# Transformer layer with biased attention, memory attention, gated convolution and output residual

A Trainium2 kernel in Tile, and a series of changes to it. Each change is traced through the code, then its result is given.

The kernel builds a list of `Step` objects and `run_steps` walks it: iteration i issues the loads of step i + 6, the in-place weight subtractions of step i, the split of step i + 2, then the matmuls of step i, its `post` calls, and the tasks placed by `at_step`, `after` and `task`. Large products go through `pair`, which forms seven block products P1 to P7 per pair of weight column blocks, each from triples of `F32R` matmuls over high and low parts. Activations live in the slots s0 to s13 of pool `big`, weights in the 12 tiles of `ring`, and intermediate rows in the 12 tiles of `cel`; projections are spilled to DRAM and brought back by `fetch` for attention. Each `Engine` wrapper keeps the instructions of its engine in code order, and Tile adds the waits between engines and for slots.

## The inputs

The reference program's inputs, by name, type and shape:

~~~text
x: float32 [1, 512, 2048]
mem: float32 [1, 256, 2048]
norm_g: float32 [1, 2048]
w_in: float32 [1, 2048, 13312]
b_gate: float32 [1, 3, 2048]
conv_w: float32 [1, 3, 512]
q_norm_g: float32 [1, 128]
k_norm_g: float32 [1, 128]
rel_table: float32 [1, 513, 8]
mem_norm_g: float32 [1, 2048]
w_mem_kv: float32 [1, 2048, 1024]
mq_norm_g: float32 [1, 128]
mk_norm_g: float32 [1, 128]
w_branch_a: float32 [1, 512, 2048]
w_branch_b: float32 [1, 1024, 2048]
w_branch_m: float32 [1, 512, 2048]
w_out: float32 [1, 2048, 2048]
~~~

## The kernel

This version passes the check below.

~~~python
import heapq
from contextlib import ExitStack
import numpy as np
import concourse.bass as bass
import concourse.tile as tile
from concourse import mybir
from concourse.masks import make_identity
from concourse._compat import with_exitstack
F32 = mybir.dt.float32
F32R = mybir.dt.float32r
AF = mybir.ActivationFunctionType
ALU = mybir.AluOpType
AX = mybir.AxisListType
PSUM = bass.MemoryType.PSUM
P = 128
D = 2048
S = 512
MEM = 256
NK = D // P
NT = S // P
NMT = MEM // P
DH = 128
HB = 8
HM = 4
KB = 2
EPS = 1e-6
NEG = -1.0e30
ZLEN = 639
A_B, A_C, A_X, A_Z = 0, 512, 1024, 1536
C_Q, C_K, C_V, C_BZ = 2048, 3072, 4096, 5120
C_MQ, C_MZ = 6144, 6656
G_A, G_B, G_M = 7168, 9216, 11264
class Engine:
    def __init__(self, tc, engine):
        self.tc, self.engine, self.last = tc, engine, None
    def __getattr__(self, op):
        def call(*args, **kwargs):
            ins = getattr(self.engine, op)(*args, **kwargs)
            if self.last is not None:
                dep = mybir.DependencyInfo(mybir.DependencyClass.NoSync, mybir.DependencyReason.DATA)
                self.tc.add_manual_dep(ins.ins, self.last, dep, reason="in order")
            self.last = ins.ins.name
            return ins
        return call
class Step:
    def __init__(self, mm, split=None):
        self.mm, self.split = mm, split
        self.loads, self.adds, self.post = [], [], []
@with_exitstack
def trunk_layer(ctx: ExitStack, tc, x, mem, gx, gm, w_in, w_kv, bg, cw, hg, relz, w_a, w_b, w_m, w_o, out):
    nc = tc.nc
    PE, ACT, DVE = Engine(tc, nc.tensor), Engine(tc, nc.scalar), Engine(tc, nc.vector)
    POOL, SP = Engine(tc, nc.gpsimd), Engine(tc, nc.sync)
    cst = ctx.enter_context(tc.tile_pool(name="cst", bufs=1))
    big = ctx.enter_context(tc.tile_pool(name="big", bufs=1))
    ring = ctx.enter_context(tc.tile_pool(name="ring", bufs=12))
    wst = ctx.enter_context(tc.tile_pool(name="wst", bufs=3))
    cel = ctx.enter_context(tc.tile_pool(name="cel", bufs=12))
    two = ctx.enter_context(tc.tile_pool(name="two", bufs=2))
    sml = ctx.enter_context(tc.tile_pool(name="sml", bufs=3))
    psp = ctx.enter_context(tc.tile_pool(name="psp", bufs=8, space=PSUM))
    dram = ctx.enter_context(tc.tile_pool(name="dram", bufs=1, space=bass.MemoryType.DRAM))
    ident = cst.tile([P, P], F32, name="ident")
    make_identity(nc, ident)
    mhalf = cst.tile([P, 8], F32, name="mhalf")
    DVE.memset(mhalf, -0.5)
    gm_sb = cst.tile([P, NK], F32, name="gm_sb")
    gx_sb = cst.tile([P, NK], F32, name="gx_sb")
    cw_sb = cst.tile([P, 3, 4], F32, name="cw_sb")
    hg_sb = cst.tile([P, 4], F32, name="hg_sb")
    qg = cst.tile([P, 4], F32, name="qg")
    junk = cst.tile([P, S], F32, name="junk")
    rm = [cst.tile([P, 1], F32, name=f"rm{t}") for t in range(NMT)]
    def slot(i, name, shape=(P, 4, S), dtype=F32):
        return big.tile(list(shape), dtype, tag=f"s{i}", name=name)
    def cell(name, shape=(P, S)):
        return cel.tile(list(shape), F32, tag="c", name=name)
    def raw_tile(name, shape=(P, KB, S)):
        return ring.tile(list(shape), F32, tag="raw", name=name)
    def bank(name, shape=(P, S)):
        return psp.tile(list(shape), F32, tag="ps", name=name)
    steps, later, todo, at = [], [], [], {}
    clock, seq, budget = [0], [0], [0.0]
    LOAD, SPLIT, TASK = 6, 2, 1.35
    def after(n, fn):
        seq[0] += 1
        heapq.heappush(later, (clock[0] + n, seq[0], fn))
    def at_step(i, fn):
        at.setdefault(i, []).append(fn)
    def task(cost, fn):
        todo.append((cost, fn))
    def run_steps():
        for i in range(-LOAD, len(steps)):
            clock[0] = i
            if i + LOAD < len(steps):
                for fn in steps[i + LOAD].loads:
                    fn()
            if i >= 0:
                for fn in steps[i].adds:
                    fn()
            if 0 <= i + SPLIT < len(steps) and steps[i + SPLIT].split:
                steps[i + SPLIT].split()
            if i >= 0:
                steps[i].mm()
                for fn in steps[i].post:
                    fn()
            for fn in at.pop(i, []):
                fn()
            while later and later[0][0] <= i:
                heapq.heappop(later)[2]()
            budget[0] = min(budget[0] + TASK, TASK)
            while todo and budget[0] > 0:
                cost, fn = todo.pop(0)
                budget[0] -= cost
                fn()
        flush()
    def flush():
        while later or todo:
            if later:
                clock[0] = max(clock[0], later[0][0])
                heapq.heappop(later)[2]()
            else:
                todo.pop(0)[1]()
    def rstd_of(ss, n, scale, name, r=None):
        v = sml.tile([P, n], F32, tag="rv", name=f"v_{name}")
        DVE.tensor_scalar(v, ss, scale, EPS, ALU.mult, ALU.add)
        if r is None:
            r = sml.tile([P, n], F32, tag="rr", name=f"r_{name}")
        POOL.tensor_tensor(r, v, mhalf[:, :n], op=ALU.pow)
        t = sml.tile([P, n], F32, tag="rt", name=f"t_{name}")
        DVE.tensor_mul(t, r, r)
        DVE.tensor_mul(t, t, v)
        DVE.tensor_scalar(t, t, -0.5, 1.5, ALU.mult, ALU.add)
        DVE.tensor_mul(r, r, t)
        return r
    def squares(xt, name):
        ss4 = sml.tile([P, 4], F32, tag="ss4", name=f"ss4_{name}")
        for j in range(4):
            ACT.activation(junk, xt[:, j, :], AF.Square, accum_out=ss4[:, j:j + 1])
        return ss4
    def row_rstd(ss4, name, r=None):
        ss = sml.tile([P, 1], F32, tag="ss", name=f"ss_{name}")
        DVE.tensor_reduce(ss, ss4, axis=AX.X, op=ALU.add)
        return rstd_of(ss, 1, 1.0 / D, name, r)
    def split(hi, lo, f):
        ACT.copy(hi, f)
        DVE.tensor_tensor(lo, f, hi.bitcast(F32), op=ALU.subtract)
    def split_w(raw, name):
        hi = wst.tile([P, KB, S], F32R, tag="whi", name=f"whi_{name}")
        lo = wst.tile([P, KB, S], F32R, tag="wlo", name=f"wlo_{name}")
        split(hi, lo, raw)
        return hi, lo
    def load(src, name):
        raw = raw_tile(f"raw_{name}")
        SP.dma_start(raw, src.rearrange("(k p) n -> p k n", p=P))
        return raw
    def products(banks, w, acts, first, last, cont=False):
        whi, wlo = w
        for kk in range(KB):
            for t, ps in enumerate(banks):
                hi, lo = acts(kk, t)
                for i, (l, r) in enumerate(((hi, whi), (hi, wlo), (lo, whi))):
                    PE.matmul(ps, l, r[:, kk, :], start=first and kk == 0 and i == 0,
                              stop=last and kk == KB - 1 and i == 2, skip_group_check=cont)
    def slab(name, src, nk, act, nt, done):
        state = {}
        n = nk // KB
        for c in range(n):
            def do_load(c=c):
                state["raw", c] = load(src[c * KB * P:(c + 1) * KB * P, :], f"{name}_{c}")
            def do_split(c=c):
                state["w", c] = split_w(state["raw", c], f"{name}_{c}")
            def mm(c=c):
                if c == 0:
                    state["ps"] = [bank(f"ps_{name}_{t}") for t in range(nt)]
                products(state["ps"], state["w", c], lambda kk, t: act(c * KB + kk, t), c == 0, c == n - 1)
            st = Step(mm, do_split)
            st.loads.append(do_load)
            if c == n - 1:
                st.post.append(lambda: [done(t, state["ps"][t]) for t in range(nt)])
            steps.append(st)
    ORDER = ("P1", "P5", "P6", "P3", "P7", "P2", "P4")
    LEFT = {"P1": "A11", "P5": "S1", "P6": "S2", "P3": "S4", "P7": "S3", "P2": "A12", "P4": "A22"}
    def pair(name, left, w, done, bias=None):
        n = NK // 2 // KB
        s0 = len(steps)
        raw, ps, cs, st8 = {}, {}, {}, {}
        def loader(b, kh, nh, c):
            def fn():
                raw[b, c] = load(w(kh, nh, c), f"{name}_{b}{c}")
            return fn
        def sub(dst, a, b, c):
            return lambda: DVE.tensor_tensor(raw[dst, c], raw[a, c], raw[b, c], op=ALU.subtract)
        source = {"P1": "11", "P5": "11", "P6": "11", "P3": "22", "P7": "12", "P2": "21", "P4": "21"}
        key = {"P1": "X", "P5": "Z", "P6": "Y", "P3": "Z", "P7": "Y", "P2": "V", "P4": "Y"}
        def bias_of(i):
            return st8["bias"][:, i, :]
        def evac(p):
            b = ps[key[p]]
            new = lambda what: [cell(f"{what}_{name}{t}") for t in range(2)]
            if p == "P1":
                if bias is None:
                    cs["a"] = cs["b"] = new("pa")
                    for t in range(2):
                        ACT.copy(cs["a"][t], b[t])
                else:
                    cs["a"], cs["b"] = new("pa"), new("pb")
                    for t in range(2):
                        DVE.tensor_tensor(cs["a"][t], b[t], bias_of(0), op=ALU.add)
                        DVE.tensor_tensor(cs["b"][t], b[t], bias_of(1), op=ALU.add)
            if p == "P5":
                cs["f"] = new("pf")
                for t in range(2):
                    DVE.tensor_tensor(cs["f"][t], b[t], cs["b"][t], op=ALU.add)
            if p == "P6":
                cs["e"] = new("pe") if bias is None else cs["b"]
                for t in range(2):
                    DVE.tensor_tensor(cs["e"][t], b[t], cs["b"][t], op=ALU.add)
            if p == "P3":
                for t in range(2):
                    DVE.tensor_tensor(cs["e"][t], b[t], cs["e"][t], op=ALU.add)
                done(1, 0, cs["e"])
            if p == "P7":
                for t in range(2):
                    DVE.tensor_tensor(cs["f"][t], b[t], cs["f"][t], op=ALU.add)
                done(1, 2, cs["f"])
            if p == "P2":
                cs["g"] = new("pg")
                for t in range(2):
                    DVE.tensor_tensor(cs["g"][t], b[t], cs["a"][t], op=ALU.add)
                done(0, 0, cs["g"])
            if p == "P4":
                for t in range(2):
                    DVE.tensor_tensor(cs["a"][t], b[t], cs["a"][t], op=ALU.add)
                done(0, 2, cs["a"])
        for p in ORDER:
            for c in range(n):
                def do_split(p=p, c=c):
                    st8["w", p, c] = split_w(raw[source[p], c], f"{name}_{p}_{c}")
                def mm(p=p, c=c):
                    k = key[p]
                    if k not in ps:
                        ps[k] = [bank(f"ps{k}_{name}_{t}") for t in range(2)]
                    hi, lo = left(LEFT[p])
                    opens = p in ("P1", "P5", "P6", "P2")
                    def acts(kk, t):
                        kt, ts = c * KB + kk, slice(t * P, (t + 1) * P)
                        return hi[:, kt, ts], lo[:, kt, ts]
                    products(ps[k], st8["w", p, c], acts, opens and c == 0, c == n - 1, not opens)
                st = Step(mm, do_split)
                if c == n - 1:
                    st.post.append(lambda p=p: evac(p))
                steps.append(st)
        for c in range(n):
            steps[s0 + c].loads.append(loader("11", 0, 0, c))
            steps[s0 + 1 + c].loads.append(loader("12", 0, 1, c))
            steps[s0 + 7 + c].loads.append(loader("22", 1, 1, c))
            steps[s0 + 19 + c].loads.append(loader("21", 1, 0, c))
            steps[s0 + c].adds.append(sub("11", "12", "11", c))
            steps[s0 + 5 + c].adds.append(sub("11", "22", "11", c))
            steps[s0 + (10, 12, 14, 16)[c]].adds.append(sub("12", "22", "12", c))
            steps[s0 + (20, 21, 22, 24)[c]].adds.append(sub("21", "21", "11", c))
        if bias is not None:
            def load_bias():
                st8["bias"] = bias()
            steps[s0].loads.append(load_bias)
    S_OF = {"A11": (0, 1), "S1": (2, 3), "S2": (4, 5), "S4": (6, 7), "S3": (8, 9), "A12": (10, 11), "A22": (12, 13)}
    def piece(dst, src, t, j):
        SP.dma_start(dst[:, j, :], src[t * P:(t + 1) * P, j * S:(j + 1) * S])
    SP.dma_start(gm_sb, gm)
    mraw = [slot(t, f"mem{t}") for t in range(NMT)]
    xraw = [slot((13, 9, 8, 6)[t], f"x{t}") for t in range(NT)]
    mT = []
    def first_loads(j):
        for t in range(NMT):
            piece(mraw[t], mem, t, j)
    first_loads(0)
    def mem_piece(t, k4):
        if not mT:
            for i in range(4):
                mT.append(slot((4, 5, 10, 11)[i], f"mT{i}", (P, 8, MEM), F32R))
        pt = bank(f"pt_mem{t}_{k4}", (P, 4, P))
        for j in range(4):
            PE.transpose(pt[:, j, :], mraw[t][:, k4, j * P:(j + 1) * P], ident)
        hs = cell(f"hs_mem{t}_{k4}", (P, 4, P))
        DVE.tensor_tensor(hs, pt, gm_sb[:, 4 * k4:4 * k4 + 4].unsqueeze(2).broadcast_to([P, 4, P]), op=ALU.mult)
        i, j, ts = k4 // 2, (k4 % 2) * 4, slice(t * P, (t + 1) * P)
        hi, lo = mT[i][:, j:j + 4, ts], mT[2 + i][:, j:j + 4, ts]
        ACT.copy(hi, hs)
        POOL.tensor_tensor(lo, hs, hi.bitcast(F32), op=ALU.subtract)
    def mem_rstd(t):
        row_rstd(squares(mraw[t], f"mem{t}"), f"mem{t}", rm[t])
    def act_mem(k, t):
        ts = slice(t * P, (t + 1) * P)
        return mT[k // 8][:, k % 8, ts], mT[2 + k // 8][:, k % 8, ts]
    def heads_out(name, cells, t0, gcol, dst):
        st = {}
        n = len(cells)
        def sq(i, h2):
            if "ss" not in st:
                st["ss"] = sml.tile([P, 8], F32, tag="ss8", name=f"ss_{name}{t0}")
            for h in (2 * h2, 2 * h2 + 1):
                ACT.activation(junk[:, :DH], cells[i][:, h * DH:(h + 1) * DH], AF.Square,
                               accum_out=st["ss"][:, 4 * i + h:4 * i + h + 1])
        def rstd():
            st["r"] = rstd_of(st["ss"][:, :4 * n], 4 * n, 1.0 / DH, f"{name}{t0}")
        def scale(i):
            for h in range(4):
                hs = cells[i][:, h * DH:(h + 1) * DH]
                ACT.mul(hs, hs, st["r"][:, 4 * i + h:4 * i + h + 1])
        def turn(i):
            pt = bank(f"pq_{name}{t0 + i}", (P, 4, P))
            for h in range(4):
                PE.transpose(pt[:, h, :], cells[i][:, h * DH:(h + 1) * DH], ident)
            qt = cell(f"qt_{name}{t0 + i}", (P, 4, P))
            ACT.mul(qt, pt, gcol)
            after(2, lambda: SP.dma_start(dst(t0 + i), qt))
        for i in range(n):
            task(0.9, lambda i=i: sq(i, 0))
            task(0.9, lambda i=i: sq(i, 1))
        task(2.7, rstd)
        for i in range(n):
            task(1.1, lambda i=i: scale(i))
        for i in range(n):
            task(1.0, lambda i=i: turn(i))
    mk_d = dram.tile([P, HM, MEM], F32, name="mk_d")
    mv_d = dram.tile([P, NMT, S], F32, name="mv_d")
    mk_c = []
    def kv_steps():
        st = {"ps": {}}
        for c in range(NK // KB):
            for half in range(2):
                def do_load(c=c, half=half):
                    st["raw", c, half] = load(w_kv[c * KB * P:(c + 1) * KB * P, half * S:(half + 1) * S], f"kv{half}_{c}")
                def do_split(c=c, half=half):
                    st["w", c, half] = split_w(st["raw", c, half], f"kv{half}_{c}")
                def mm(c=c, half=half):
                    if c == 0:
                        st["ps"][half] = [bank(f"ps_kv{half}_{t}") for t in range(NMT)]
                    products(st["ps"][half], st["w", c, half], lambda kk, t: act_mem(c * KB + kk, t),
                             c == 0, c == NK // KB - 1)
                s = Step(mm, do_split)
                s.loads.append(do_load)
                if c == NK // KB - 1:
                    def post(half=half):
                        cells = []
                        for t in range(NMT):
                            kv = cell(f"kv{half}_{t}")
                            ACT.mul(kv, st["ps"][half][t], rm[t])
                            cells.append(kv)
                            if half:
                                after(2, lambda t=t, kv=kv: SP.dma_start(mv_d[:, t, :], kv))
                        if not half:
                            heads_out("mk", cells, 0, hg_sb[:, 3:4], lambda t: mk_d[:, :, t * P:(t + 1) * P])
                    s.post.append(post)
                steps.append(s)
    kv_steps()
    for j in range(1, 4):
        steps[j - 1].loads.append(lambda j=j: first_loads(j))
    steps[3].loads.append(lambda: [SP.dma_start(d, s) for d, s in ((gx_sb, gx), (hg_sb, hg), (cw_sb, cw))])
    for i in range(16):
        steps[4 + 3 * i // 4].loads.append(lambda i=i: piece(xraw[i // 4], x, i // 4, i % 4))
    for k4 in range(4):
        at_step(-3 if k4 == 0 else 2 * k4 - 2, lambda k4=k4: [mem_piece(t, k4) for t in range(NMT)])
        if k4 == 0:
            at_step(-3, lambda: None)
    for t in range(NMT):
        at_step(8 + t, lambda t=t: mem_rstd(t))
    at_step(5, lambda: DVE.tensor_scalar_mul(qg, hg_sb, float(DH) ** -0.5))
    class Blocks:
        def __init__(self, pre, slots, place):
            self.pre, self.slots, self.place, self.at, self.part = pre, slots, place, {}, {}
        def f(self, key, i):
            if key == (1, 1):
                if key not in self.part:
                    self.part[key] = [two.tile([P, 4, MEM], F32, tag="b", name=f"{self.pre}f_11{j}") for j in range(2)]
                return self.part[key][i]
            if key not in self.part:
                name = self.pre + "f_" + "".join(map(str, key))
                self.part[key] = slot(self.place[key], name, (P, 8, MEM))
            return self.part[key][:, 4 * i:4 * i + 4, :]
        def split(self, b, i, key):
            if b not in self.at:
                self.at[b] = [slot(n, f"{self.pre}{b}_{w}", (P, 8, MEM), F32R)
                              for n, w in zip(self.slots[b], ("hi", "lo"))]
            rows = slice(4 * i, 4 * i + 4)
            split(self.at[b][0][:, rows, :], self.at[b][1][:, rows, :], self.f(key, i))
        def combine(self, d, a, b, op, i):
            DVE.tensor_tensor(self.f(d, i), self.f(a, i), self.f(b, i), op=op)
        def do(self, what, i):
            if what == "s1":
                self.combine("S12", (0, 1), (1, 1), ALU.add, i)
            elif what == "s2":
                self.combine("S12", "S12", (0, 0), ALU.subtract, i)
            elif what == "s4":
                self.combine("S4", (1, 0), "S12", ALU.subtract, i)
            elif what == "s3":
                self.combine((0, 1), (0, 0), (0, 1), ALU.subtract, i)
            else:
                key = {"A11": (0, 0), "S1": "S12", "S2": "S12", "S4": "S4", "S3": (0, 1), "A12": (1, 0), "A22": (1, 1)}
                self.split(what, i, key[what])
        def left(self, b):
            return self.at[b]
    H = Blocks("h", S_OF, {(0, 0): 12, (0, 1): 13, (1, 0): 7, "S12": 9, "S4": 8})
    def x_norm(t):
        r = row_rstd(squares(xraw[t], f"x{t}"), f"x{t}")
        for j in range(4):
            if j % 2:
                ACT.mul(xraw[t][:, j, :], xraw[t][:, j, :], r)
            else:
                DVE.tensor_scalar_mul(xraw[t][:, j, :], xraw[t][:, j, :], r)
    def x_turn(t, k4):
        pt = bank(f"pt_x{t}_{k4}", (P, 4, P))
        for j in range(4):
            PE.transpose(pt[:, j, :], xraw[t][:, k4, j * P:(j + 1) * P], ident)
        DVE.tensor_tensor(H.f((k4 // 2, t // 2), k4 % 2)[:, :, (t % 2) * P:(t % 2 + 1) * P], pt,
                          gx_sb[:, 4 * k4:4 * k4 + 4].unsqueeze(2).broadcast_to([P, 4, P]), op=ALU.mult)
    for t in range(NT):
        b = 6 + 3 * t
        at_step(b, lambda t=t: x_norm(t))
        at_step(b + 1, lambda t=t: [x_turn(t, 0), x_turn(t, 1)])
        at_step(b + 2, lambda t=t: [x_turn(t, 2), x_turn(t, 3)])
    for i in range(2):
        for n, what in ((12 + i, "A11"), (17, "s1"), (17, "S1"), (19, "s2"), (20, "s4"), (21, "S2"), (22 + i, "S4"),
                        (23, "s3"), (24 + i, "S3"), (18 + i, "A12"), (29 + i, "A22")):
            at_step(n, lambda i=i, what=what: H.do(what, i))
    def w_pair(src, c0, c1=None):
        cols = (c0, c0 + S if c1 is None else c1)
        def w(kh, nh, c):
            r = (kh * NK // 2 + c * KB) * P
            return src[r:r + KB * P, cols[nh]:cols[nh] + S]
        return w
    q_d = dram.tile([P, HB, S], F32, name="q_d")
    k_d = dram.tile([P, HB, S], F32, name="k_d")
    v_d = dram.tile([P, NT, 2 * S], F32, name="v_d")
    z_d = dram.tile([P, NT, 2 * S], F32, name="z_d")
    mq_d = dram.tile([P, HM, S], F32, name="mq_d")
    mz_d = dram.tile([P, NT, S], F32, name="mz_d")
    y_d = dram.tile([P, 4, S], F32, name="y_d")
    wt_d = dram.tile([P, 4, S], F32, name="wt_d")
    g_d = [dram.tile([P, NT, D], F32, name=f"g_d{b}") for b in "abm"]
    def spill(dst, cells, t0, n=2):
        for i, c in enumerate(cells):
            after(n, lambda i=i, c=c: SP.dma_start(dst(t0 + i), c))
    def qk_done(name, gcol, d):
        def done(half, t0, cells):
            heads_out(f"{name}{half}", cells, t0, gcol, lambda t: d[:, 4 * half:4 * half + 4, t * P:(t + 1) * P])
        return done
    def silu(c, name):
        sg = cell(f"sg_{name}")
        ACT.activation(sg, c, AF.Sigmoid)
        DVE.tensor_mul(c, c, sg)
    def v_done(half, t0, cells):
        spill(lambda t: v_d[:, t, half * S:(half + 1) * S], cells, t0)
    def silu_out(cells, t0, dst, name):
        for i, c in enumerate(cells):
            task(0.7, lambda i=i, c=c: [silu(c, name), after(2, lambda: SP.dma_start(dst(t0 + i), c))])
    def bz_done(half, t0, cells):
        silu_out(cells, t0, lambda t: z_d[:, t, half * S:(half + 1) * S], "bz")
    def mqz_done(half, t0, cells):
        if half:
            silu_out(cells, t0, lambda t: mz_d[:, t, :], "mz")
        else:
            heads_out("mq", cells, t0, qg[:, 2:3], lambda t: mq_d[:, :, t * P:(t + 1) * P])
    pair("q", H.left, w_pair(w_in, C_Q), qk_done("q", qg[:, 0:1], q_d))
    pair("k", H.left, w_pair(w_in, C_K), qk_done("k", hg_sb[:, 1:2], k_d))
    pair("v", H.left, w_pair(w_in, C_V), v_done)
    kept, uT = {}, []
    def turned(c, name, put):
        pt = bank(f"pt_{name}", (P, 4, P))
        for j in range(4):
            PE.transpose(pt[:, j, :], c[:, j * P:(j + 1) * P], ident)
        put(pt)
    def conv():
        for j in range(4):
            u = uT[j // 2][:, j % 2, :]
            y = cell(f"cv{j}")
            ACT.mul(y, u, cw_sb[:, 2, j:j + 1])
            DVE.scalar_tensor_tensor(y[:, 1:], u[:, :S - 1], cw_sb[:, 1, j:j + 1], y[:, 1:], ALU.mult, ALU.add)
            DVE.scalar_tensor_tensor(y[:, 2:], u[:, :S - 2], cw_sb[:, 0, j:j + 1], y[:, 2:], ALU.mult, ALU.add)
            after(3, lambda j=j, y=y: SP.dma_start(y_d[:, j, :], y))
    def u_turn(t, c):
        if not uT:
            uT.extend(two.tile([P, 2, S], F32, tag="b", name=f"uT{i}") for i in range(2))
        def put(pt):
            for i in range(2):
                ACT.copy(uT[i][:, :, t * P:(t + 1) * P], pt[:, 2 * i:2 * i + 2, :])
        turned(c, f"u{t}", put)
        if t == NT - 1:
            task(1.5, conv)
    def cx_done(half, t0, cells):
        for i, c in enumerate(cells):
            t = t0 + i
            if half:
                kept["x", t] = c
            else:
                def go(t=t, c=c):
                    DVE.tensor_mul(c, c, kept["x", t])
                    task(0.8, lambda: u_turn(t, c))
                task(0.1, go)
    def w_turn(t, c):
        def put(pt):
            wt = cell(f"wt{t}", (P, 4, P))
            ACT.copy(wt, pt)
            after(2, lambda: SP.dma_start(wt_d[:, :, t * P:(t + 1) * P], wt))
        turned(c, f"w{t}", put)
    def bz_conv_done(half, t0, cells):
        for i, c in enumerate(cells):
            t = t0 + i
            if half:
                kept["z", t] = c
                task(0.7, lambda c=c: silu(c, "az"))
            else:
                def go(t=t, c=c):
                    DVE.tensor_mul(c, c, kept["z", t])
                    task(0.8, lambda: w_turn(t, c))
                task(0.1, go)
    pair("cx", H.left, w_pair(w_in, A_C, A_X), cx_done)
    pair("bz", H.left, w_pair(w_in, C_BZ), bz_done)
    pair("mqz", H.left, w_pair(w_in, C_MQ), mqz_done)
    pair("az", H.left, w_pair(w_in, A_B, A_Z), bz_conv_done)
    def gate_pair(br, i, gc):
        bi = "abm".index(br)
        def bias():
            b = two.tile([P, 2, S], F32, tag="b", name=f"bg_{br}{i}")
            row = bg[bi:bi + 1, i * 2 * S:(i + 1) * 2 * S]
            SP.dma_start(b, row.broadcast_to([P, 2 * S]).rearrange("p (a n) -> p a n", a=2))
            return b
        def done(half, t0, cells):
            for k, c in enumerate(cells):
                task(0.7, lambda k=k, c=c: [
                    ACT.activation(c, c, AF.Sigmoid),
                    after(1, lambda: SP.dma_start(g_d[bi][:, t0 + k, (2 * i + half) * S:(2 * i + half + 1) * S], c))])
        pair(f"g{br}{i}", H.left, w_pair(w_in, gc + 2 * S * i), done, bias)
    for br, gc in (("a", G_A), ("b", G_B), ("m", G_M)):
        for i in range(2):
            gate_pair(br, i, gc)
    n_h = len(steps)
    att = {}
    LAG_T, LAG_V = 2, 4
    def fetch(i, name, src, shape):
        att[name] = slot(i, name, shape)
        SP.dma_start(att[name], src)
    def fetches():
        for g in range(2):
            s = 4 * g
            hs, cs = slice(4 * g, 4 * g + 4), slice(g * S, (g + 1) * S)
            yield (s, f"q{g}", q_d[:, hs, :], (P, 4, S))
            yield (s + 1, f"k{g}", k_d[:, hs, :], (P, 4, S))
            yield (s + 2, f"v{g}", v_d[:, :, cs], (P, NT, S))
            yield (s + 3, f"z{g}", z_d[:, :, cs], (P, NT, S))
        yield (8, "mq", mq_d[:, :, :], (P, 4, S))
        yield (9, "mk", mk_d[:, :, :], (P, 4, MEM))
        yield (10, "mv", mv_d[:, :, :], (P, NMT, S))
        yield (11, "mz", mz_d[:, :, :], (P, NT, S))
    for i, args in enumerate(fetches()):
        at_step(n_h - 24 + (0, 0, 4, 4, 8, 8, 12, 12, 16, 16, 20, 20)[i], lambda args=args: fetch(*args))
    def bias_of(h):
        bias = cell(f"bias{h}")
        skew = dram.tile([P, ZLEN], F32, tag="skew", name=f"skew{h}", bufs=2)
        SP.dma_start(skew, relz[h:h + 1, :].broadcast_to([P, ZLEN]))
        SP.dma_start(bias, bass.AP(tensor=skew.tensor, offset=skew.offset + 127, ap=[[ZLEN - 1, P], [1, S]]))
        DVE.memset(bias[0:64, S - 64:], NEG)
        return bias
    units = [("b", h, t) for h in range(HB) for t in range(NT)] + [("m", h, t) for h in range(HM) for t in range(NT)]
    live = {}
    bias_h = {}
    def operands(kind, h):
        g, j = h // 4, h % 4
        if kind == "b":
            return att[f"q{g}"][:, j, :], att[f"k{g}"][:, j, :], att[f"v{g}"], att[f"z{g}"]
        return att["mq"][:, j, :], att["mk"][:, j, :], att["mv"], att["mz"]
    def scores(u):
        kind, h, t = units[u]
        n = (t + 1) * P if kind == "b" else MEM
        qT, kT, _, _ = operands(kind, h)
        ps = bank(f"psc_{kind}{u}")
        PE.matmul(ps[:, :n], qT[:, t * P:(t + 1) * P], kT[:, :n], start=True, stop=True)
        p = cell(f"p_{kind}{u}")
        nm = sml.tile([P, 1], F32, tag="nm", name=f"nm{u}")
        rs = sml.tile([P, 1], F32, tag="rs", name=f"rs{u}")
        if kind == "b":
            DVE.tensor_tensor_reduce(p[:, :n], ps[:, :n], bias_h[h][:, S - n:], -1.0, 3.0e38, ALU.add, ALU.min, nm)
            ACT.activation(p[:, :n], p[:, :n], AF.Exp, bias=nm, scale=-1.0, accum_out=rs)
        else:
            DVE.tensor_reduce(nm, ps[:, :n], axis=AX.X, op=ALU.max, negate=True)
            ACT.activation(p[:, :n], ps[:, :n], AF.Exp, bias=nm, accum_out=rs)
        live[u] = {"p": p, "rs": rs, "n": n}
    def turn(u):
        kind, h, t = units[u]
        L = live[u]
        ri = sml.tile([P, 1], F32, tag="ri", name=f"ri{u}", bufs=6)
        DVE.reciprocal(ri, L["rs"])
        pt = bank(f"ptp_{kind}{u}")
        for kt in range(L["n"] // P):
            PE.transpose(pt[:, kt * P:(kt + 1) * P], L["p"][:, kt * P:(kt + 1) * P], ident)
        pT = cell(f"pT_{kind}{u}")
        ACT.copy(pT[:, :L["n"]], pt[:, :L["n"]])
        L.update(ri=ri, pT=pT)
    def values(u):
        kind, h, t = units[u]
        L, j = live.pop(u), h % 4
        _, _, v, z = operands(kind, h)
        js, nt = slice(j * DH, (j + 1) * DH), L["n"] // P
        po = bank(f"po_{kind}{u}", (P, DH))
        for kt in range(nt):
            PE.matmul(po, L["pT"][:, kt * P:(kt + 1) * P], v[:, kt, js], start=(kt == 0), stop=(kt == nt - 1))
        DVE.scalar_tensor_tensor(z[:, t, js], po, L["ri"], z[:, t, js], ALU.mult, ALU.mult)
    ysp = {}
    def y_turn(name, z, t, a, b):
        if name not in ysp:
            ysp[name] = (slot(a, f"{name}_hi", dtype=F32R), slot(b, f"{name}_lo", dtype=F32R))
        pt = bank(f"pt_{name}{t}", (P, 4, P))
        for j in range(4):
            PE.transpose(pt[:, j, :], z[:, t, j * DH:(j + 1) * DH], ident)
        ts = slice(t * P, (t + 1) * P)
        hi, lo = ysp[name][0][:, :, ts], ysp[name][1][:, :, ts]
        ACT.copy(hi, pt)
        DVE.tensor_tensor(lo, pt, hi.bitcast(F32), op=ALU.subtract)
    def att_step(u):
        def mm():
            if u < len(units):
                kind, h, t = units[u]
                if kind == "b" and t == 0:
                    for k in ((0, 1) if h == 0 else (h + 1,)):
                        if k < HB:
                            bias_h[k] = bias_of(k)
                scores(u)
            if 0 <= u - LAG_T < len(units):
                turn(u - LAG_T)
            if 0 <= u - LAG_V < len(units):
                values(u - LAG_V)
        return mm
    ends = {16: ("yb0", "z0", 12, 13), 32: ("yb1", "z1", 0, 1), 48: ("ym", "mz", 2, 3)}
    for u in range(len(units) + LAG_V):
        st = Step(att_step(u))
        e = u - LAG_V + 1
        if e in ends:
            name, z, a, b = ends[e]
            st.post.append(lambda name=name, z=z, a=a, b=b: [
                after(1 + t // 2, lambda t=t: y_turn(name, att[z], t, a, b)) for t in range(NT)])
        steps.append(st)
    def ya_of():
        ysp["ya"] = (slot(4, "ya_hi", dtype=F32R), slot(5, "ya_lo", dtype=F32R))
        for i in range(2):
            a, b = raw_tile(f"yT{i}"), raw_tile(f"wT{i}")
            SP.dma_start(a, y_d[:, 2 * i:2 * i + 2, :])
            SP.dma_start(b, wt_d[:, 2 * i:2 * i + 2, :])
            def go(i=i, a=a, b=b):
                DVE.tensor_mul(a, a, b)
                split(ysp["ya"][0][:, 2 * i:2 * i + 2, :], ysp["ya"][1][:, 2 * i:2 * i + 2, :], a)
            after(6 + 2 * i, go)
    at_step(n_h + 40, ya_of)
    def act_y(names):
        def act(k, t):
            hi, lo = ysp[names[k // 4]]
            ts = slice(t * P, (t + 1) * P)
            return hi[:, k % 4, ts], lo[:, k % 4, ts]
        return act
    mg = {}
    M_SLOT = (6, 7, 8, 9)
    def branch(br, n, src, nk, names, first, end):
        bi = "abm".index(br)
        ns = slice(n * S, (n + 1) * S)
        g = {}
        s0 = len(steps)
        def get_g():
            for t in range(NT):
                g[t] = cell(f"g_{br}{n}_{t}")
                SP.dma_start(g[t], g_d[bi][:, t, ns])
        def done(t, ps):
            if first:
                if t == 0:
                    mg[n] = slot(M_SLOT[n], f"mg{n}")
                DVE.tensor_tensor(mg[n][:, t, :], ps, g[t], op=ALU.mult)
                return
            DVE.tensor_tensor(g[t], ps, g[t], op=ALU.mult)
            DVE.tensor_tensor(mg[n][:, t, :], mg[n][:, t, :], g[t], op=ALU.add)
            if end is not None:
                after(1, lambda: end(n, t))
        slab(f"w{br}{n}", src[:, ns], nk, act_y(names), NT, done)
        steps[s0 + 1].loads.append(get_g)
    M = Blocks("m", {"A11": (4, 5), "S1": (0, 1), "S2": (12, 13), "S4": (2, 3), "S3": (10, 7), "A12": (9, 8),
                     "A22": (6, 11)}, {(0, 0): 10, (0, 1): 11, (1, 0): 6, "S12": 7, "S4": 8})
    def m_turn(n, t):
        pt = bank(f"pt_m{n}_{t}", (P, 4, P))
        for j in range(4):
            PE.transpose(pt[:, j, :], mg[n][:, t, j * P:(j + 1) * P], ident)
        ACT.copy(M.f((n // 2, t // 2), n % 2)[:, :, (t % 2) * P:(t % 2 + 1) * P], pt)
    n_c = len(steps)
    for n in range(4):
        branch("a", n, w_a, 4, ("ya",), True, None)
        branch("m", n, w_m, HM, ("ym",), False, None)
        branch("b", n, w_b, HB, ("yb0", "yb1"), False, m_turn)
    n_o = len(steps)
    for n, what, i in ((-7, "A11", 0), (-6, "A11", 1), (-2, "s1", 0), (1, "S1", 0), (1, "s1", 1), (1, "S1", 1),
                       (3, "s2", 0), (3, "s2", 1), (4, "s4", 0), (4, "S2", 0), (5, "s4", 1), (5, "S2", 1),
                       (7, "S4", 0), (8, "S4", 1), (10, "s3", 0), (10, "s3", 1), (11, "S3", 0), (12, "S3", 1),
                       (14, "A12", 0), (15, "A12", 1), (18, "A22", 0), (19, "A22", 1)):
        at_step(n_o + n, lambda what=what, i=i: M.do(what, i))
    def out_pair(i):
        xs = {}
        def done(half, t0, cells):
            ns = slice((2 * i + half) * S, (2 * i + half + 1) * S)
            for k, c in enumerate(cells):
                ts = slice((t0 + k) * P, (t0 + k + 1) * P)
                xr = xs.pop((half, t0 + k))
                DVE.tensor_tensor(c, c, xr, op=ALU.add)
                SP.dma_start(out[ts, ns], c)
        def get_x(half, t0):
            ns = slice((2 * i + half) * S, (2 * i + half + 1) * S)
            for t in (t0, t0 + 1):
                xs[half, t] = cell(f"xr{i}")
                SP.dma_start(xs[half, t], x[t * P:(t + 1) * P, ns])
        s0 = len(steps)
        pair(f"o{i}", M.left, w_pair(w_o, 2 * S * i), done)
        for n, args in ((15, (1, 0)), (19, (1, 2)), (23, (0, 0)), (27, (0, 2))):
            steps[s0 + n].loads.append(lambda args=args: get_x(*args))
    for i in range(2):
        out_pair(i)
    run_steps()
def kernel(x, mem, norm_g, w_in, b_gate, conv_w, q_norm_g, k_norm_g, rel_table,
           mem_norm_g, w_mem_kv, mq_norm_g, mk_norm_g, w_branch_a, w_branch_b, w_branch_m, w_out):
    import concourse.bacc as bacc
    from concourse.bass_utils import run_bass_kernel_spmd as run
    def cols(v, n):
        return np.ascontiguousarray(np.asarray(v).reshape(n, P).T)
    rev = np.asarray(rel_table)[0, ::-1, :].T
    relz = np.concatenate([np.repeat(rev[:, :1], 255, axis=1), rev[:, :384]], axis=1)
    ins = {
        "x": np.asarray(x)[0],
        "mem": np.asarray(mem)[0],
        "gx": cols(norm_g, NK),
        "gm": cols(mem_norm_g, NK),
        "w_in": np.asarray(w_in)[0],
        "w_kv": np.asarray(w_mem_kv)[0],
        "bg": np.asarray(b_gate)[0],
        "cw": np.asarray(conv_w)[0].reshape(3, 4, P).transpose(2, 0, 1),
        "hg": np.stack([np.asarray(g)[0] for g in (q_norm_g, k_norm_g, mq_norm_g, mk_norm_g)], axis=1),
        "relz": relz,
        "w_a": np.asarray(w_branch_a)[0],
        "w_b": np.asarray(w_branch_b)[0],
        "w_m": np.asarray(w_branch_m)[0],
        "w_o": np.asarray(w_out)[0],
    }
    nc = bacc.Bacc("TRN2", target_bir_lowering=False, num_devices=1, dynamic_dma_scratch_size=2048)
    arrays, args = {}, []
    for name, a in ins.items():
        a = np.ascontiguousarray(a)
        arrays[f"in_{name}"] = a
        args.append(nc.dram_tensor(f"in_{name}", a.shape, mybir.dt.from_np(a.dtype), kind="ExternalInput").ap())
    args.append(nc.dram_tensor("out_y", (S, D), F32, kind="ExternalOutput").ap())
    with tile.TileContext(nc) as tc:
        trunk_layer(tc, *args)
    r = run(nc, [arrays], core_ids=[0])
    return r.results[0]["out_y"].reshape(1, S, D)
~~~

## The check

Each version is built for the chip and then run in the instruction-level simulator with its race detector on. The run must end, and the outputs must be finite and agree with the reference within bounds. A version can fail by a data race (a PSUM bank conflict among them), a semaphore race, a deadlock, NaN or inf, wrong values, a read of memory that it has not written, or a refusal by the build. The simulator fills memory that was never written with NaN and refuses most reads of bytes that still belong to an earlier tile. Tile gives a tile its slot at its first write; tiles of one tag take their slots in the order in which the code first writes them, while other ready work may be reordered; a deadlock over slots is found when the kernel is built.

## Change 1, to the kernel above

~~~diff
--- before.py
+++ after.py
@@ -264,11 +264,11 @@
             def load_bias():
                 st8["bias"] = bias()
             steps[s0].loads.append(load_bias)
-    S_OF = {"A11": (0, 1), "S1": (2, 3), "S2": (4, 5), "S4": (6, 7), "S3": (8, 9), "A12": (10, 11), "A22": (12, 13)}
+    S_OF = {"A11": (0, 1), "A12": (10, 11), "S3": (2, 3), "S1": (6, 8), "S4": (7, 12), "S2": (4, 5), "A22": (9, 13)}
     def piece(dst, src, t, j):
         SP.dma_start(dst[:, j, :], src[t * P:(t + 1) * P, j * S:(j + 1) * S])
     SP.dma_start(gm_sb, gm)
-    mraw = [slot(t, f"mem{t}") for t in range(NMT)]
+    mraw = [slot(2 + t, f"mem{t}") for t in range(NMT)]
     xraw = [slot((13, 9, 8, 6)[t], f"x{t}") for t in range(NT)]
     mT = []
     def first_loads(j):
@@ -277,22 +277,16 @@
     first_loads(0)
     def mem_piece(t, k4):
         if not mT:
-            for i in range(4):
-                mT.append(slot((4, 5, 10, 11)[i], f"mT{i}", (P, 8, MEM), F32R))
+            for i in range(2):
+                mT.append(slot(4 + i, f"mT{i}", (P, 8, MEM)))
         pt = bank(f"pt_mem{t}_{k4}", (P, 4, P))
         for j in range(4):
             PE.transpose(pt[:, j, :], mraw[t][:, k4, j * P:(j + 1) * P], ident)
-        hs = cell(f"hs_mem{t}_{k4}", (P, 4, P))
-        DVE.tensor_tensor(hs, pt, gm_sb[:, 4 * k4:4 * k4 + 4].unsqueeze(2).broadcast_to([P, 4, P]), op=ALU.mult)
-        i, j, ts = k4 // 2, (k4 % 2) * 4, slice(t * P, (t + 1) * P)
-        hi, lo = mT[i][:, j:j + 4, ts], mT[2 + i][:, j:j + 4, ts]
-        ACT.copy(hi, hs)
-        POOL.tensor_tensor(lo, hs, hi.bitcast(F32), op=ALU.subtract)
+        j = (k4 % 2) * 4
+        DVE.tensor_tensor(mT[k4 // 2][:, j:j + 4, t * P:(t + 1) * P], pt,
+                          gm_sb[:, 4 * k4:4 * k4 + 4].unsqueeze(2).broadcast_to([P, 4, P]), op=ALU.mult)
     def mem_rstd(t):
         row_rstd(squares(mraw[t], f"mem{t}"), f"mem{t}", rm[t])
-    def act_mem(k, t):
-        ts = slice(t * P, (t + 1) * P)
-        return mT[k // 8][:, k % 8, ts], mT[2 + k // 8][:, k % 8, ts]
     def heads_out(name, cells, t0, gcol, dst):
         st = {}
         n = len(cells)
@@ -332,14 +326,14 @@
             for half in range(2):
                 def do_load(c=c, half=half):
                     st["raw", c, half] = load(w_kv[c * KB * P:(c + 1) * KB * P, half * S:(half + 1) * S], f"kv{half}_{c}")
-                def do_split(c=c, half=half):
-                    st["w", c, half] = split_w(st["raw", c, half], f"kv{half}_{c}")
                 def mm(c=c, half=half):
                     if c == 0:
                         st["ps"][half] = [bank(f"ps_kv{half}_{t}") for t in range(NMT)]
-                    products(st["ps"][half], st["w", c, half], lambda kk, t: act_mem(c * KB + kk, t),
-                             c == 0, c == NK // KB - 1)
-                s = Step(mm, do_split)
+                    for k in range(c * KB, (c + 1) * KB):
+                        for t, ps in enumerate(st["ps"][half]):
+                            PE.matmul(ps, mT[k // 8][:, k % 8, t * P:(t + 1) * P], st["raw", c, half][:, k % KB, :],
+                                      start=k == 0, stop=k == NK - 1)
+                s = Step(mm)
                 s.loads.append(do_load)
                 if c == NK // KB - 1:
                     def post(half=half):
@@ -401,7 +395,7 @@
                 self.split(what, i, key[what])
         def left(self, b):
             return self.at[b]
-    H = Blocks("h", S_OF, {(0, 0): 12, (0, 1): 13, (1, 0): 7, "S12": 9, "S4": 8})
+    H = Blocks("h", S_OF, {(0, 0): 12, (0, 1): 13, (1, 0): 7, "S12": 9, "S4": 13})
     def x_norm(t):
         r = row_rstd(squares(xraw[t], f"x{t}"), f"x{t}")
         for j in range(4):
@@ -416,13 +410,13 @@
         DVE.tensor_tensor(H.f((k4 // 2, t // 2), k4 % 2)[:, :, (t % 2) * P:(t % 2 + 1) * P], pt,
                           gx_sb[:, 4 * k4:4 * k4 + 4].unsqueeze(2).broadcast_to([P, 4, P]), op=ALU.mult)
     for t in range(NT):
-        b = 6 + 3 * t
+        b = 2 + 2 * t
         at_step(b, lambda t=t: x_norm(t))
         at_step(b + 1, lambda t=t: [x_turn(t, 0), x_turn(t, 1)])
         at_step(b + 2, lambda t=t: [x_turn(t, 2), x_turn(t, 3)])
     for i in range(2):
-        for n, what in ((12 + i, "A11"), (17, "s1"), (17, "S1"), (19, "s2"), (20, "s4"), (21, "S2"), (22 + i, "S4"),
-                        (23, "s3"), (24 + i, "S3"), (18 + i, "A12"), (29 + i, "A22")):
+        for n, what in ((6 + i, "A11"), (8 + i, "A12"), (11, "s1"), (12, "s3"), (13, "S3"), (14, "S1"), (15, "s2"),
+                        (16, "s4"), (17 + i, "S4"), (19 + i, "S2"), (22 + i, "A22")):
             at_step(n, lambda i=i, what=what: H.do(what, i))
     def w_pair(src, c0, c1=None):
         cols = (c0, c0 + S if c1 is None else c1)
~~~

The change gives the `w_kv` products plain `F32` operands, reassigns the slots of `S_OF`, `mraw`, `mT` and "S4", and moves `x_norm`, `x_turn` and the `H` tasks to earlier steps. Two things are to be checked: whether every `piece` of `xraw[t]` is issued before `x_norm(t)` reads it, and whether each `fetch` can get its slot from the `H` blocks without stalling loads that those blocks' products need.

`piece(xraw[i // 4], x, i // 4, i % 4)` stays in the loads of `steps[4 + 3 * i // 4]`, and the loads of step s run at iteration s - 6. For t = 3, i = 12 to 15 gives steps 13, 13, 14, 15, so the four quarters are issued at iterations 7, 7, 8 and 9. `b = 2 + 2 * t` puts `x_norm(3)` at iteration 8, where `squares` reads `xt[:, 3, :]`. That quarter's load is traced one iteration later, so nothing orders it first, and ACT reads memory of x3 that was never written. For t = 0, 1, 2 the last pieces go at 0, 3, 6 and the norms at 2, 4, 6, with loads first within an iteration.

In the last `H` pair, P7 reads slots 2 and 3 until step n_h - 9, while "v0" and "z0" are issued for them at n_h - 20. P7's "12" and "22" loads end at n_h - 24, ahead of both. "mk" for slot 9, at n_h - 8, waits for P4, whose "21" loads end at n_h - 12. The fetches hold; the read of x3 does not.

Verdict: it reads memory that it has not written, or goes out of bounds.

Result: the version read memory that it had not written, or went out of bounds.

~~~text
RuntimeError: Attempt to read data for sbuf tensor x3_102 (id: 21) accessed memory that's uninitialized
~~~

## Change 2, to the kernel above

~~~diff
--- before.py
+++ after.py
@@ -368,21 +368,22 @@
         at_step(8 + t, lambda t=t: mem_rstd(t))
     at_step(5, lambda: DVE.tensor_scalar_mul(qg, hg_sb, float(DH) ** -0.5))
     class Blocks:
-        def __init__(self, pre, slots, place):
-            self.pre, self.slots, self.place, self.at, self.part = pre, slots, place, {}, {}
-        def f(self, key, i):
-            if key == (1, 1):
-                if key not in self.part:
-                    self.part[key] = [two.tile([P, 4, MEM], F32, tag="b", name=f"{self.pre}f_11{j}") for j in range(2)]
-                return self.part[key][i]
+        def __init__(self, pre, slots, first):
+            self.pre, self.slots, self.at, self.part = pre, slots, {}, {}
+            self.place = {(0, 0): first, (0, 1): slots["S3"][1], (1, 0): slots["A12"][1],
+                          (1, 1): slots["A22"][1], "S12": slots["S2"][1], "S4": slots["S4"][1]}
+        def whole(self, key):
             if key not in self.part:
                 name = self.pre + "f_" + "".join(map(str, key))
-                self.part[key] = slot(self.place[key], name, (P, 8, MEM))
-            return self.part[key][:, 4 * i:4 * i + 4, :]
-        def split(self, b, i, key):
+                self.part[key] = slot(self.place[key], name, (P, 8, MEM), F32R)
+            return self.part[key]
+        def f(self, key, i):
+            return self.whole(key)[:, 4 * i:4 * i + 4, :].bitcast(F32)
+        def split(self, b, i, key, keep=False):
             if b not in self.at:
-                self.at[b] = [slot(n, f"{self.pre}{b}_{w}", (P, 8, MEM), F32R)
-                              for n, w in zip(self.slots[b], ("hi", "lo"))]
+                hi, lo = self.slots[b]
+                self.at[b] = (slot(hi, f"{self.pre}{b}_hi", (P, 8, MEM), F32R),
+                              slot(lo, f"{self.pre}{b}_lo", (P, 8, MEM), F32R) if keep else self.whole(key))
             rows = slice(4 * i, 4 * i + 4)
             split(self.at[b][0][:, rows, :], self.at[b][1][:, rows, :], self.f(key, i))
         def combine(self, d, a, b, op, i):
@@ -398,10 +399,10 @@
                 self.combine((0, 1), (0, 0), (0, 1), ALU.subtract, i)
             else:
                 key = {"A11": (0, 0), "S1": "S12", "S2": "S12", "S4": "S4", "S3": (0, 1), "A12": (1, 0), "A22": (1, 1)}
-                self.split(what, i, key[what])
+                self.split(what, i, key[what], what in ("A11", "S1"))
         def left(self, b):
             return self.at[b]
-    H = Blocks("h", S_OF, {(0, 0): 12, (0, 1): 13, (1, 0): 7, "S12": 9, "S4": 8})
+    H = Blocks("h", S_OF, S_OF["S3"][0])
     def x_norm(t):
         r = row_rstd(squares(xraw[t], f"x{t}"), f"x{t}")
         for j in range(4):
~~~

The change drops most separate low-part tiles in `Blocks`, writing the low part over the block's own tile, and derives `place` from the `slots` argument. Two things are to be checked: whether the slot of each `H` part can be released by `xraw` or `mT` before work queued behind that part's first write, and whether `(1, 0)` still holds its full values when "s4" reads it.

`S_OF["S3"][0]` places (0, 0) in slot 8, held by x2. `x_turn(0, 0)` writes it on DVE at step 7, yet x2's normalization and turns come at steps 12 to 14, behind that write: a circle. At the second place, "A12" writes its low part over (1, 0) at steps 18 and 19, and "s4" reads (1, 0) at 20, so the values would be wrong.

A third place is met before either. The `M` call still passes `{(0, 0): 10, (0, 1): 11, (1, 0): 6, "S12": 7, "S4": 8}`, now received as `first`. `slot` formats this dict into `tag=f"s{i}"`, a fifteenth tag beside s0 to s13.

`big` then needs 15 × 8 = 120 KiB, `ring` 48, `wst` 24 and `cel` 24: 216 KiB. The Trainium skill (SBUF — State Buffer) gives 224 KiB per partition, and `junk` and `ident` take 2.5 more, leaving under 6. `two` still needs 2 × 4 = 8 KiB for `uT` and the gate biases. Its space is refused as `trunk_layer` closes its pools, before the context exit that assigns slots.

Verdict: the build refuses it.

Result: the version was refused by the build.

~~~text
ValueError: Not enough space for pool "two" with 8 kb per partition, max_allocated=0 in MemoryType.SB. There was 3 kb per partition left
  Pool allocated at kernel.py:59
  line 755, in kernel: trunk_layer(tc, *args)
~~~

## Change 3, to the kernel above

~~~diff
--- before.py
+++ after.py
@@ -337,9 +337,11 @@
                 def mm(c=c, half=half):
                     if c == 0:
                         st["ps"][half] = [bank(f"ps_kv{half}_{t}") for t in range(NMT)]
-                    products(st["ps"][half], st["w", c, half], lambda kk, t: act_mem(c * KB + kk, t),
-                             c == 0, c == NK // KB - 1)
-                s = Step(mm, do_split)
+                    for k in range(c * KB, (c + 1) * KB):
+                        for t, ps in enumerate(st["ps"][half]):
+                            PE.matmul(ps, mT[k // 8][:, k % 8, t * P:(t + 1) * P], st["raw", c, half][:, k % KB, :],
+                                      start=k == 0, stop=k == NK - 1)
+                s = Step(mm)
                 s.loads.append(do_load)
                 if c == NK // KB - 1:
                     def post(half=half):
~~~

The change computes the `w_kv` products with one matmul per block, from `mT[0]`, `mT[1]` and the raw weights, and leaves `do_split` defined but not passed to `Step`. Two things are to be checked: whether `PE.matmul` accepts an `F32R` `mT` tile beside an `F32` raw tile, and whether the products stay within bounds without the low parts in `mT[2]` and `mT[3]`.

`mT.append(slot((4, 5, 10, 11)[i], f"mT{i}", (P, 8, MEM), F32R))` is untouched, so `mT[0]` and `mT[1]` are `F32R`. `st["raw", c, half]` comes from `raw_tile`, which allocates `F32`. The new `PE.matmul` takes the first as its stationary operand and the second as its moving operand, with no `bitcast` on either. Elsewhere the two sides agree: `products` pairs `F32R` with `F32R`, while `scores` and `values` pair `F32` with `F32`. A matmul with a 32-bit operand must have both operands of one dtype, so this pair is illegal. It is met when `run_steps` calls `steps[0].mm()`, at c = 0, half = 0, k = 0, t = 0.

`Step(mm)` leaves `split` as None, so no `whi` or `wlo` is made for these steps, and `mT[2]` and `mT[3]` are written by POOL but read by nothing. That drops the `lo` by `whi` term, which concerns values only. The refusal comes while instructions are still being traced, so no product is ever computed and the bounds are never tested.

Verdict: the build refuses it.

Result: the version was refused by the build.

~~~text
AssertionError: matmul: lhsT has dtype dt.float32r and rhs dt.float32; when either input is float32 or float32r both must have the same dtype (the compiler back end fails NEFF generation with NCC_IBIR034 "Mixing of 32-bit and non-32-bit Matmult inputs not supported"); tensor_copy one operand into a tile of the other's dtype
  line 723, in trunk_layer: run_steps()
  line 104, in run_steps: steps[i].mm()
  line 342, in mm: PE.matmul(ps, mT[k // 8][:, k % 8, t * P:(t + 1) * P], st["raw", c, half][:, k % KB, :],
  line 38, in call: ins = getattr(self.engine, op)(*args, **kwargs)
~~~

## Change 4, to the kernel above

~~~diff
--- before.py
+++ after.py
@@ -332,14 +332,14 @@
             for half in range(2):
                 def do_load(c=c, half=half):
                     st["raw", c, half] = load(w_kv[c * KB * P:(c + 1) * KB * P, half * S:(half + 1) * S], f"kv{half}_{c}")
-                def do_split(c=c, half=half):
-                    st["w", c, half] = split_w(st["raw", c, half], f"kv{half}_{c}")
                 def mm(c=c, half=half):
                     if c == 0:
                         st["ps"][half] = [bank(f"ps_kv{half}_{t}") for t in range(NMT)]
-                    products(st["ps"][half], st["w", c, half], lambda kk, t: act_mem(c * KB + kk, t),
-                             c == 0, c == NK // KB - 1)
-                s = Step(mm, do_split)
+                    for k in range(c * KB, (c + 1) * KB):
+                        for t, ps in enumerate(st["ps"][half]):
+                            PE.matmul(ps, mT[k // 8][:, k % 8, t * P:(t + 1) * P], st["raw", c, half][:, k % KB, :],
+                                      start=k == 0, stop=k == NK - 1)
+                s = Step(mm)
                 s.loads.append(do_load)
                 if c == NK // KB - 1:
                     def post(half=half):
~~~

The change removes `do_split` from `kv_steps` and multiplies the high-part tiles of `mT` directly by the raw `w_kv` tiles, one matmul per block. Two things are to be checked: whether the keys and values keep enough precision when `mT[2]` and `mT[3]` are not read, and whether the operand types of `mT` and `st["raw", c, half]` may meet in one `PE.matmul`.

`mem_piece` still writes `ACT.copy(hi, hs)` into `mT[0]` and `mT[1]`, and `POOL.tensor_tensor(lo, hs, hi.bitcast(F32), op=ALU.subtract)` into `mT[2]` and `mT[3]`. The old `products` summed `hi` by `whi`, `hi` by `wlo` and `lo` by `whi`. The new single matmul uses the unsplit weights, which covers the first two terms, and loses the third because nothing reads `mT[2]` or `mT[3]`. That alters the keys and values numerically; it would be judged only when the kernel runs.

The operand types are settled earlier. `mT` tiles are created with `(P, 8, MEM), F32R`, and `raw_tile` creates `st["raw", c, half]` as `F32`. The call hands the first over as `mT[k // 8][:, k % 8, t * P:(t + 1) * P]` and the second as `st["raw", c, half][:, k % KB, :]`, neither bitcast. A matmul with a 32-bit operand needs the same dtype on both sides. Step 0 is a `w_kv` step, so its `mm()` builds this mixed pair with k = 0 and t = 0 at iteration 0, and the build refuses it there.

Verdict: the build refuses it.

Result: the version was refused by the build.

~~~text
AssertionError: matmul: lhsT has dtype dt.float32r and rhs dt.float32; when either input is float32 or float32r both must have the same dtype (the compiler back end fails NEFF generation with NCC_IBIR034 "Mixing of 32-bit and non-32-bit Matmult inputs not supported"); tensor_copy one operand into a tile of the other's dtype
  line 721, in trunk_layer: run_steps()
  line 104, in run_steps: steps[i].mm()
  line 340, in mm: PE.matmul(ps, mT[k // 8][:, k % 8, t * P:(t + 1) * P], st["raw", c, half][:, k % KB, :],
  line 38, in call: ins = getattr(self.engine, op)(*args, **kwargs)
~~~

## Change 5, to the kernel above

~~~diff
--- before.py
+++ after.py
@@ -638,7 +638,7 @@
         if e in ends:
             name, z, a, b = ends[e]
             st.post.append(lambda name=name, z=z, a=a, b=b: [
-                after(1 + t // 2, lambda t=t: y_turn(name, att[z], t, a, b)) for t in range(NT)])
+                after(1 + t, lambda t=t: y_turn(name, att[z], t, a, b)) for t in range(NT)])
         steps.append(st)
     def ya_of():
         ysp["ya"] = (slot(4, "ya_hi", dtype=F32R), slot(5, "ya_lo", dtype=F32R))
~~~

The change spreads the four `y_turn` calls that follow each group of attention units over four steps instead of two. Two things are to be checked: whether `att[z]` keeps its slot until the last of its four turns has read it, and whether all four column blocks of `ysp["ym"]` are written before the first `branch("m", ...)` matmuls read them.

`ends` maps 16, 32 and 48 to "z0", "z1" and "mz" in slots 3, 7 and 11. Their last turns now run at n_h + 23, n_h + 39 and n_h + 55. Slot 3 is next written for `ym_lo` at n_h + 52, slot 7 for `mg[1]` in the second round of branches, and slot 11 for block (0, 1) of `M` from n_h + 60. Every `att[z]` therefore outlives its turns.

For "ym", e = 48 falls at u = 51, the last attention step, and n_c = n_h + 52. `after(1 + t, ...)` places the turns at n_c, n_c + 1, n_c + 2 and n_c + 3. `branch("a", 0, ...)` has 4 // 2 = 2 steps, so the first "m" matmuls are step n_c + 2. `run_steps` calls `steps[i].mm()` before it empties `later`. At that point only t = 0 and 1 have been written. `products` loops t over all four banks and reads `hi[:, 0, 256:384]` for t = 2, before its `y_turn` is traced. `ym_hi` sits in slot 2, whose previous tile is "v0", so those bytes still hold "v0". On a chip too, the product would use stale values.

Verdict: it reads memory that it has not written, or goes out of bounds.

Result: the version read memory that it had not written, or went out of bounds.

~~~text
RuntimeError: Attempt to read data for sbuf tensor ym_hi_9477 (id: 1568) accessed memory that's potentially conflicting with
  - v0_8025 (line 75, id: 1235)
~~~

## Change 6, to the kernel above

~~~diff
--- before.py
+++ after.py
@@ -264,11 +264,11 @@
             def load_bias():
                 st8["bias"] = bias()
             steps[s0].loads.append(load_bias)
-    S_OF = {"A11": (0, 1), "S1": (2, 3), "S2": (4, 5), "S4": (6, 7), "S3": (8, 9), "A12": (10, 11), "A22": (12, 13)}
+    S_OF = {"A11": (0, 1), "A12": (10, 11), "S3": (2, 3), "S1": (6, 8), "S4": (7, 12), "S2": (4, 5), "A22": (9, 13)}
     def piece(dst, src, t, j):
         SP.dma_start(dst[:, j, :], src[t * P:(t + 1) * P, j * S:(j + 1) * S])
     SP.dma_start(gm_sb, gm)
-    mraw = [slot(t, f"mem{t}") for t in range(NMT)]
+    mraw = [slot(2 + t, f"mem{t}") for t in range(NMT)]
     xraw = [slot((13, 9, 8, 6)[t], f"x{t}") for t in range(NT)]
     mT = []
     def first_loads(j):
@@ -277,22 +277,16 @@
     first_loads(0)
     def mem_piece(t, k4):
         if not mT:
-            for i in range(4):
-                mT.append(slot((4, 5, 10, 11)[i], f"mT{i}", (P, 8, MEM), F32R))
+            for i in range(2):
+                mT.append(slot(4 + i, f"mT{i}", (P, 8, MEM)))
         pt = bank(f"pt_mem{t}_{k4}", (P, 4, P))
         for j in range(4):
             PE.transpose(pt[:, j, :], mraw[t][:, k4, j * P:(j + 1) * P], ident)
-        hs = cell(f"hs_mem{t}_{k4}", (P, 4, P))
-        DVE.tensor_tensor(hs, pt, gm_sb[:, 4 * k4:4 * k4 + 4].unsqueeze(2).broadcast_to([P, 4, P]), op=ALU.mult)
-        i, j, ts = k4 // 2, (k4 % 2) * 4, slice(t * P, (t + 1) * P)
-        hi, lo = mT[i][:, j:j + 4, ts], mT[2 + i][:, j:j + 4, ts]
-        ACT.copy(hi, hs)
-        POOL.tensor_tensor(lo, hs, hi.bitcast(F32), op=ALU.subtract)
+        j = (k4 % 2) * 4
+        DVE.tensor_tensor(mT[k4 // 2][:, j:j + 4, t * P:(t + 1) * P], pt,
+                          gm_sb[:, 4 * k4:4 * k4 + 4].unsqueeze(2).broadcast_to([P, 4, P]), op=ALU.mult)
     def mem_rstd(t):
         row_rstd(squares(mraw[t], f"mem{t}"), f"mem{t}", rm[t])
-    def act_mem(k, t):
-        ts = slice(t * P, (t + 1) * P)
-        return mT[k // 8][:, k % 8, ts], mT[2 + k // 8][:, k % 8, ts]
     def heads_out(name, cells, t0, gcol, dst):
         st = {}
         n = len(cells)
@@ -332,14 +326,14 @@
             for half in range(2):
                 def do_load(c=c, half=half):
                     st["raw", c, half] = load(w_kv[c * KB * P:(c + 1) * KB * P, half * S:(half + 1) * S], f"kv{half}_{c}")
-                def do_split(c=c, half=half):
-                    st["w", c, half] = split_w(st["raw", c, half], f"kv{half}_{c}")
                 def mm(c=c, half=half):
                     if c == 0:
                         st["ps"][half] = [bank(f"ps_kv{half}_{t}") for t in range(NMT)]
-                    products(st["ps"][half], st["w", c, half], lambda kk, t: act_mem(c * KB + kk, t),
-                             c == 0, c == NK // KB - 1)
-                s = Step(mm, do_split)
+                    for k in range(c * KB, (c + 1) * KB):
+                        for t, ps in enumerate(st["ps"][half]):
+                            PE.matmul(ps, mT[k // 8][:, k % 8, t * P:(t + 1) * P], st["raw", c, half][:, k % KB, :],
+                                      start=k == 0, stop=k == NK - 1)
+                s = Step(mm)
                 s.loads.append(do_load)
                 if c == NK // KB - 1:
                     def post(half=half):
@@ -357,15 +351,13 @@
     kv_steps()
     for j in range(1, 4):
         steps[j - 1].loads.append(lambda j=j: first_loads(j))
-    steps[3].loads.append(lambda: [SP.dma_start(d, s) for d, s in ((gx_sb, gx), (hg_sb, hg), (cw_sb, cw))])
+    steps[2].loads.append(lambda: [SP.dma_start(d, s) for d, s in ((gx_sb, gx), (hg_sb, hg), (cw_sb, cw))])
     for i in range(16):
-        steps[4 + 3 * i // 4].loads.append(lambda i=i: piece(xraw[i // 4], x, i // 4, i % 4))
+        steps[3 + i // 2].loads.append(lambda i=i: piece(xraw[i // 4], x, i // 4, i % 4))
     for k4 in range(4):
-        at_step(-3 if k4 == 0 else 2 * k4 - 2, lambda k4=k4: [mem_piece(t, k4) for t in range(NMT)])
-        if k4 == 0:
-            at_step(-3, lambda: None)
+        at_step((-3, 0, 3, 5)[k4], lambda k4=k4: [mem_piece(t, k4) for t in range(NMT)])
     for t in range(NMT):
-        at_step(8 + t, lambda t=t: mem_rstd(t))
+        at_step(9 + t, lambda t=t: mem_rstd(t))
     at_step(5, lambda: DVE.tensor_scalar_mul(qg, hg_sb, float(DH) ** -0.5))
     class Blocks:
         def __init__(self, pre, slots, place):
@@ -401,7 +393,7 @@
                 self.split(what, i, key[what])
         def left(self, b):
             return self.at[b]
-    H = Blocks("h", S_OF, {(0, 0): 12, (0, 1): 13, (1, 0): 7, "S12": 9, "S4": 8})
+    H = Blocks("h", S_OF, {(0, 0): 12, (0, 1): 13, (1, 0): 7, "S12": 9, "S4": 13})
     def x_norm(t):
         r = row_rstd(squares(xraw[t], f"x{t}"), f"x{t}")
         for j in range(4):
@@ -416,13 +408,13 @@
         DVE.tensor_tensor(H.f((k4 // 2, t // 2), k4 % 2)[:, :, (t % 2) * P:(t % 2 + 1) * P], pt,
                           gx_sb[:, 4 * k4:4 * k4 + 4].unsqueeze(2).broadcast_to([P, 4, P]), op=ALU.mult)
     for t in range(NT):
-        b = 6 + 3 * t
+        b = 2 + 2 * t
         at_step(b, lambda t=t: x_norm(t))
         at_step(b + 1, lambda t=t: [x_turn(t, 0), x_turn(t, 1)])
         at_step(b + 2, lambda t=t: [x_turn(t, 2), x_turn(t, 3)])
     for i in range(2):
-        for n, what in ((12 + i, "A11"), (17, "s1"), (17, "S1"), (19, "s2"), (20, "s4"), (21, "S2"), (22 + i, "S4"),
-                        (23, "s3"), (24 + i, "S3"), (18 + i, "A12"), (29 + i, "A22")):
+        for n, what in ((6 + i, "A11"), (8 + i, "A12"), (11, "s1"), (12, "s3"), (13, "S3"), (14, "S1"), (15, "s2"),
+                        (16, "s4"), (17 + i, "S4"), (19 + i, "S2"), (22 + i, "A22")):
             at_step(n, lambda i=i, what=what: H.do(what, i))
     def w_pair(src, c0, c1=None):
         cols = (c0, c0 + S if c1 is None else c1)
~~~

The change runs the `w_kv` products in plain `F32`, reassigns the slots of `S_OF`, `mraw`, `mT` and "S4", and issues the `x` loads, `x_norm`, `x_turn` and `H` tasks earlier. Two things are to be checked: whether each slot's earlier tile has its last read before the next tile's first write, and whether each `fetch` waiting on an `H` block leaves the loads that block's products need ahead of it.

`mraw` now holds slots 2 and 3, last read by `mem_rstd` at steps 9 and 10; "S3" first writes them at 13. Slots 0, 1, 10 and 11 have no earlier tile when "A11" and "A12" start at 6 and 8. `mT` in 4 and 5 is read until step 15; "S2" starts at 19. The x loads end at iteration 4, before `x_norm(3)` at 8. Slots 6 and 8 lose x3 and x2 at 10 and 8; "S1" starts at 14. Slots 7 and 12 are last read by "s4" at 16 and "s2" at 15; "S4" starts at 17. Slot 9 passes from x1 (6) to "S12" (11 to 20), slot 13 from x0 (4) to (0, 1) (7 to 13) to the "S4" block (16 to 18); "A22" takes both at 22.

In the last pair, "v0" and "z0", issued at n_h - 20, wait on SP for P7 to end at n_h - 9. P7's "12" and "22" loads were issued by n_h - 24. "mk" for slot 9, issued at n_h - 8, waits for P4, whose "21" loads ended at n_h - 12. The last pair's own cells are 8 of the 12 in `cel`, so the spills queued behind these waits free none that it needs, and no wait closes a circle.

Verdict: it passes the check.

Result: the version passed the check.

## Change 7, to the kernel above

~~~diff
--- before.py
+++ after.py
@@ -357,15 +357,13 @@
     kv_steps()
     for j in range(1, 4):
         steps[j - 1].loads.append(lambda j=j: first_loads(j))
-    steps[3].loads.append(lambda: [SP.dma_start(d, s) for d, s in ((gx_sb, gx), (hg_sb, hg), (cw_sb, cw))])
+    steps[2].loads.append(lambda: [SP.dma_start(d, s) for d, s in ((gx_sb, gx), (hg_sb, hg), (cw_sb, cw))])
     for i in range(16):
-        steps[4 + 3 * i // 4].loads.append(lambda i=i: piece(xraw[i // 4], x, i // 4, i % 4))
+        steps[3 + i // 2].loads.append(lambda i=i: piece(xraw[i // 4], x, i // 4, i % 4))
     for k4 in range(4):
-        at_step(-3 if k4 == 0 else 2 * k4 - 2, lambda k4=k4: [mem_piece(t, k4) for t in range(NMT)])
-        if k4 == 0:
-            at_step(-3, lambda: None)
+        at_step((-3, 0, 3, 5)[k4], lambda k4=k4: [mem_piece(t, k4) for t in range(NMT)])
     for t in range(NMT):
-        at_step(8 + t, lambda t=t: mem_rstd(t))
+        at_step(9 + t, lambda t=t: mem_rstd(t))
     at_step(5, lambda: DVE.tensor_scalar_mul(qg, hg_sb, float(DH) ** -0.5))
     class Blocks:
         def __init__(self, pre, slots, place):
~~~

The change issues the `gx`, `hg`, `cw` and `x` loads at earlier steps, and moves two `mem_piece` groups and both `mem_rstd` calls one step later. Two things are to be checked: whether each `mT` block is written before the first `w_kv` matmul that reads it, and whether `mem_rstd` finishes with `mraw` before "A11" takes its slots and fills `rm` before `post` reads it.

`mem_piece(t, k4)` now stands at iterations -3, 0, 3 and 5 for k4 = 0 to 3. Chunk c of `w_kv` runs at steps 2c and 2c + 1 and reads blocks 2c and 2c + 1, which lie in group k4 = c // 2. The first readers of the four groups are steps 0, 4, 8 and 12, so each group is traced before its matmuls and Tile orders PE behind the `hi` and `lo` writes. The `mraw` quarters themselves are issued before the loop and at -6, -5 and -4.

`mem_rstd` reads `mraw` in slots 0 and 1 at steps 9 and 10, and "A11" first writes those slots at 12. ACT and DVE keep code order, so the squares stand ahead of the copy that needs the slots, and no circle forms. `rm` is read by `post` at steps 14 and 15. The x pieces go at iterations -3 to 4 into slots 13, 9, 8 and 6, which hold nothing earlier, with the norms at 6, 9, 12 and 15. `gx_sb` and `hg_sb`, issued at -4, precede `x_turn(0, 0)` at 7 and `qg` at 5.

Verdict: it passes the check.

Result: the version passed the check.
